# A change to a kernel

A Trainium2 kernel in raw Bass. Each change is traced through the code before it is run; then its result is given, and at the end why.

## The inputs

From the reference program:

~~~python
D_MODEL = 1024
BATCH = 1
SEQ = 256
DEPTH = 1
HEAD_DIM = 64
SWA_Q_HEADS = 8
SWA_KV_HEADS = 2
SWA_GROUP = SWA_Q_HEADS // SWA_KV_HEADS
WINDOW = 128
FOX_HEADS = 4
MLA_HEADS = 4
MLA_Q_RANK = 256
MLA_KV_RANK = 128
MLA_NOPE_DIM = 64
MLA_ROPE_DIM = 32
MLA_V_DIM = 64
ROPE_THETA = 10000.0
REL_BUCKETS = 32
REL_MAX_DIST = 128
D_FF = 2816
CONV_WIDTH = 3
Q_BLOCK = 128
EPS = 1e-6
NEG_INF = -1e30
SWA_WIDTH = SWA_Q_HEADS * HEAD_DIM
FOX_WIDTH = FOX_HEADS * HEAD_DIM
MLA_WIDTH = MLA_HEADS * MLA_V_DIM
MIX_WIDTH = SWA_WIDTH + FOX_WIDTH + MLA_WIDTH
SWA_COLS = (SWA_Q_HEADS + 2 * SWA_KV_HEADS) * HEAD_DIM
FOX_COLS = 3 * FOX_HEADS * HEAD_DIM + FOX_HEADS
MLA_COLS = MLA_Q_RANK + MLA_KV_RANK + MLA_ROPE_DIM
IN_COLS = SWA_COLS + FOX_COLS + MLA_COLS
MLA_QK_DIM = MLA_NOPE_DIM + MLA_ROPE_DIM
DEPTH_2 = 2
N_SB_HEADS = 8
N_MOBA_HEADS = 8
N_ATT_HEADS = N_SB_HEADS + N_MOBA_HEADS
ATT_W = N_ATT_HEADS * HEAD_DIM
SB_QBLOCK = 128
MOBA_BLOCK = 256
MOBA_TOPK = 3
NEG = -1e30
def setup_inputs(seed=0):
    out = dict(first_inputs(seed))
    for name, value in second_inputs(seed + 1).items():
        if name != "x":
            out[name + "_2"] = value
    return out
def setup_inputs(seed=0):
    import zlib
    import numpy as np
    out = dict(_drawn_inputs(seed))
    spreads = {}
    factors = {'swa_sinks': 3.27, 'conv_b': 2.961, 'ret_gn_2': 4.108}
    for name, (base, spread) in spreads.items():
        noise = np.random.default_rng([zlib.crc32(name.encode()), seed]).standard_normal(out[name].shape)
        drawn = base * np.exp(spread * noise) if base else spread * noise
        out[name] = __import__('jax').numpy.asarray(drawn.astype(out[name].dtype))
    for name, factor in factors.items():
        out[name] = (out[name] * factor).astype(out[name].dtype)
    return out
~~~

## The kernel

This version passes the check below. Parts that the changes do not touch are left out, as marked.

~~~python
import math
from contextlib import ExitStack
import concourse.bass as bass
import numpy as np
from concourse import mybir
F32 = mybir.dt.float32
F32R = mybir.dt.float32r
ACT = mybir.ActivationFunctionType
ALU = mybir.AluOpType
P = 128
S = 256
D = 1024
DT = D // P
FF = 2816
FT = FF // P
HALF = FT // 2
EPS = 1e-6
GN_EPS = 1e-5
NEG = -1e30
# ... lines 20 to 35 left out
UNIT_OF = {LAT0: 0, LAT1: 1, KA: 2, QA0: 3, ROWS0: 4, ROWS1: 4, MLA: 6, QA1: 10, QF: 11, KF: 12}
# ... lines 37 to 47 left out
        self.chunk0, self.unit0 = chunk0, unit0
# ... lines 49 to 69 left out
        ph = out[name] = Phase(name, n, kt, nb, per, chunk, unit)
# ... lines 71 to 76 left out
    for ph in ORDER:
# ... lines 78 to 87 left out
    for at, steps_, f in ADA_STEPS:
# ... lines 89 to 93 left out
COLS = {}
# ... lines 95 to 102 left out
ARENA = 17152
ADA0 = ARENA - 2 * CHUNK
EARLY = [("y", 2048), ("sq", 2048)]
# ... lines 106 to 108 left out
FFN = EARLY + [("u", 1024), ("g", 512), ("hid", 512)]
ATT2 = [("q", 2048), ("k", 2048), ("v", 2048)] + TAB2 + [("z", 384 * 8), ("s", 1152)]
RET = [("q", 2048), ("k", 2048), ("v", 4096)] + TAB3 + [("inner", 1536), ("t", 2048), ("sq", 1024), ("g", 2048), ("rb", S)]
# ... lines 112 to 122 left out
def steps(eng, n, lead, tail, body):
    lead = min(lead, n)
    trips = (n - lead - tail) // UNROLL
    if trips < 2:
        trips = 0
    for c in range(lead):
        body(Step(c))
    if trips:
        with eng.Fori(0, trips) as i:
            for j in range(UNROLL):
                body(Step(lead + j, i))
    for c in range(lead + trips * UNROLL, n):
        body(Step(c))
NORM_GROUPS = [[8], [2, 1], [4, 2], [2], [], [8], [], [8], [8], [8], [8], [8]]
PRE, LATENT, GROUP, GROUP_F, POST, FFNPRE, FFNPOST, L0, L0F, L1, L1F, FINAL = range(12)
# ... lines 138 to 140 left out
def nth(norm):
    return sum(bool(NORM_GROUPS[i]) for i in range(norm + 1))
# ... lines 143 to 152 left out
DEFERRED = (FFNPRE, L0, L0F, L1, L1F)
DEFERRED_CHUNKS = 3
ROW_STAGE = {FFNPRE: 0, L0: 1}
ZW = S + 2
def deferred_before(norm):
    return sum(i < norm for i in DEFERRED)
def additions(norm, n):
    if norm in (PRE, GROUP):
        return 0
    if norm in DEFERRED:
        return 5 if norm == L0F else 6
    return max(n - 1 - 3, 0)
def group_of(norm, k):
    at = 0
    for g, n in enumerate(NORM_GROUPS[norm]):
# ... lines 168 to 173 stand in the diff
FILL = 3
def build(nc, dram):
    ctx = ExitStack()
    with ctx:
        def sb(name, n, dt=F32, parts=P):
            return ctx.enter_context(nc.sbuf_tensor(name, [parts, n], dt))
        def sem(name):
            return ctx.enter_context(nc.semaphore(name))
# ... lines 182 to 185 left out
        hid_hi, hid_lo = sb("hid_hi", FT * S, F32R), sb("hid_lo", FT * S, F32R)
        x = sb("x", DT * S)
        cols = sb("cols", NCOLS)
        ident, ones = sb("ident", P), sb("ones", S)
# ... lines 190 to 192 left out
        diag = sb("diag", 6 * P)
# ... lines 194 to 207 left out
        e0, a1, ff, a2, rt = parts(EARLY), parts(ATT1), parts(FFN), parts(ATT2), parts(RET, ARENA)
# ... lines 209 to 215 left out
        def col(name, j, n=1, rows=P):
            o = COLS[name][0]
            return cols[0:rows, o + j:o + j + n]
        psum = [ctx.enter_context(nc.psum_tensor(f"psum{i}", [P, 512], F32)) for i in range(8)]
        lin, sco, tra, att = psum[0:2], psum[2:4], psum[4:6], psum[6:8]
# ... lines 221 to 224 left out
        def spread_bank(i, g):
            return {LATENT: side, GROUP: side, GROUP_F: turned[0], FFNPRE: att[1], L0: att[1]}.get(i, sco[1])[:, g * S:(g + 1) * S]
        Z_PRE = (hid_hi[:, (FT - DT) * S:], hid_lo[:, (FT - DT) * S:])
        rbc_pre = a1["pT"][:, 0:S]
        x_in = [sem(f"x_in{i}") for i in range(2)]
        cols_in, tab1_in, tab2_in, tab3_in = (sem(n) for n in ("cols_in", "tab1_in", "tab2_in", "tab3_in"))
        onehot_in, ident_in, band_out, bias_in, y_out = sem("onehot_in"), sem("ident_in"), sem("band_out"), sem("bias_in"), sem("y_out")
        raw_in = [sem(f"raw_in{i}") for i in range(RAW_SLOTS)]
        hi_ready, split_ready, half_done = sem("hi_ready"), sem("split_ready"), sem("half_done")
        row_done = sem("row_done")
        lin_free = [sem(f"lin_free{i}") for i in range(2)]
        mla_units, v_rows, gate_turned = sem("mla_units"), sem("v_rows"), sem("gate_turned")
        rows_done, row_sq, row_copied, row_ms, row_root, row_diag, row_turned, row_x = (sem(n) for n in (
            "rows_done", "row_sq", "row_copied", "row_ms", "row_root", "row_diag", "row_turned", "row_x"))
        settled_conv, settled_qk = sem("settled_conv"), sem("settled_qk")
        ada_in = [sem(f"ada_in{i}") for i in range(2)]
        ada_sum, ada_out, cond_in, cond_ready = (sem(n) for n in ("ada_sum", "ada_out", "cond_in", "cond_ready"))
        ones_filled, band_ps, band_ready = sem("ones_filled"), sem("band_ps"), sem("band_ready")
        sq_ready, ssum_ready, pre_added = sem("sq_ready"), sem("ssum_ready"), sem("pre_added")
        ms_ready, root_ready = sem("ms_ready"), sem("root_ready")
        diag_ready, rbc_ready, t_ready = sem("diag_ready"), sem("rbc_ready"), sem("t_ready")
        hh_ready, h_tiles, x_tiles = sem("hh_ready"), sem("h_tiles"), sem("x_tiles")
# ... lines 247 to 252 stand in the diff
            "rot_ready", "rot_done", "f_in", "f_ln", "f_ready"))
        scores, scores_read, exps, probs, trans, trans_out, pv, att_out, o_hi, o_tiles = (sem(n) for n in (
            "scores", "scores_read", "exps", "probs", "trans", "trans_out", "pv", "att_out", "o_hi", "o_tiles"))
        z_ready, z_masked, z_neg, z_exp, z_ln, lm_ready, z_sum, z_sticks, stick = (sem(n) for n in (
            "z_ready", "z_masked", "z_neg", "z_exp", "z_ln", "lm_ready", "z_sum", "z_sticks", "stick"))
        conv_in, conv_tap, gelu_ready, hid_ready, hid_hh, hid_tiles = (sem(n) for n in (
            "conv_in", "conv_tap", "gelu_ready", "hid_ready", "hid_hh", "hid_tiles"))
        ret_rot, ret_s, ret_inner, v_centred, ret_o, ret_sq, ret_added, ret_ssum, ret_ms, ret_root, ret_diag, ret_rbc = (
            sem(n) for n in ("ret_rot", "ret_s", "ret_inner", "v_centred", "ret_o", "ret_sq", "ret_added", "ret_ssum", "ret_ms",
                             "ret_root", "ret_diag", "ret_rbc"))
        ret_t, ret_y, ret_hh, ret_tiles, ret_first = (sem(n) for n in ("ret_t", "ret_y", "ret_hh", "ret_tiles", "ret_first"))
# ... lines 264 to 273 left out
        def v3(ap, n):
            return ap.rearrange("p (a b) -> p a b", a=n)
        def over(ap, n):
            return ap.unsqueeze(1).to_broadcast([ap.shape[0], n, ap.shape[1]])
# ... lines 278 to 281 left out
        NORM = {
# ... lines 283 to 297 left out
        Z_PARTS = {FFNPRE: ((0, DT, FT * S - DT * ZW),), L0: ((0, DT, 0),),
# ... lines 299 to 304 left out
        def z_cut(i, k, lo_, n=S):
            parts_ = Z_PARTS[i]
            first, _, at = parts_[0] if len(parts_) == 1 or k < parts_[0][1] else parts_[1]
            return Z_IN[i][lo_][:, bass.ds((k - first) * ZW + at, n)]
        def z_shift(i, lo_, part):
            first, end, at = Z_PARTS[i][part]
# ... lines 311 to 380 left out
        def start_bank(ph, c, b):
            first = (sco, tra) if ph.name in ("up", "qkv") else (tra, att)
# ... lines 383 to 399 left out
        def _(sp):
            for k in (0, DT // 2):
                cut = slice(k * S, (k + DT // 2) * S)
                sp.dma_start(x[:, cut], dram["x"][:, cut]).then_inc(x_in[2 * k // DT], 16)
                if k == 0:
                    sp.dma_start(cols[:, :], dram["cols"]).then_inc(cols_in, 16)
            def load_ada(step, f):
                slot = f(step.j) % 2
                if f(step.j) >= 2:
                    sp.wait_ge(ada_out, step.n(lambda c: f(c) - 1))
                sp.dma_start(ada_raw[slot], dram["ada"][bass.ds(step.n(lambda c: f(c) * P), P), :]).then_inc(ada_in[slot], 16)
            def weights_of(ph):
                def load(step):
                    chunk = ph.chunk0 + step.j
                    slot, n = chunk % RAW_SLOTS, ph.size(step.j)
                    if chunk >= RAW_SLOTS:
                        sp.wait_ge(split_ready, step.n(lambda c: 2 * (ph.chunk0 + c - RAW_SLOTS + 1)))
                    src = dram[ph.name][bass.ds(step.n(lambda c: c * P), P), 0:n]
                    if chunk == 0:
                        sp.dma_start(raw[0][:, 0:n // 2], src[:, 0:n // 2]).then_inc(first_in, 16)
                        sp.dma_start(raw[0][:, n // 2:n], src[:, n // 2:n]).then_inc(raw_in[0], 16)
                        return
                    sp.dma_start(raw[slot][:, 0:n], src).then_inc(raw_in[slot], 16)
                return load
            def phase(ph):
                load = weights_of(ph)
                def one(step):
                    load(step)
                    if ph.name == "w_in" and step.j == 1:
                        sp.dma_start(ident[:, :], dram["ident"]).then_inc(ident_in, 16)
                        sp.dma_start(onehot, dram["onehot"]).then_inc(onehot_in, 16)
                        sp.dma_start(cond_silu, dram["cond"]).then_inc(cond_in, 16)
                    if ph.name == "w_in" and step.j == 3:
                        sp.dma_start(arena[:, TAB1_AT:TAB1_AT + dram["tab1"].shape[1]], dram["tab1"]).then_inc(tab1_in, 16)
                    if ph.name == "up" and step.i is None and step.j == 5:
                        sp.wait_ge(h_tiles, tiles_before(FFNPRE))
                        sp.dma_start(arena[:, TAB2_AT:TAB2_AT + dram["tab2"].shape[1]], dram["tab2"]).then_inc(tab2_in, 16)
                    if ph.name == "gu1" and step.j == 9:
                        sp.wait_ge(h_tiles, tiles_before(FINAL))
                        sp.wait_ge(ada_out, ada_before("gu1", 0))
                        sp.dma_start(cond_silu, dram["cond"]).then_inc(cond_in, 16)
# ... lines 441 to 443 left out
                steps(sp, ph.n, *{"up": (10, 0), "gu0": (12, 1), "dn0": (6, 0), "gu1": (18, 0)}.get(ph.name, (4, 0)), one)
                for c in (ph.n - 2, ph.n - 1) if ph.name != "w_in" else ():
                    for m in range(ada_here(ph.name, c)):
                        load_ada(Step(c), lambda c, m=m: ada_before(ph.name, c) + m)
            for ph in ORDER:
                if ph.name == "gu0":
# ... lines 450 to 460 stand in the diff
            def add_squares(i):
                sq, k0 = NORM[i][1], 0
                for n in NORM_GROUPS[i]:
                    acc = sq[:, k0 * S:(k0 + 1) * S]
                    for k in range(k0 + 1, k0 + 1 + additions(i, n)):
                        pool.wait_ge(sq_ready, scaled_before(i) + k + 1)
                        if k > k0 + 1:
                            pool.wait_ge(sq_added, added[0])
                        nc.gpsimd.tensor_tensor(acc, acc, sq[:, k * S:(k + 1) * S], ALU.add).then_inc(sq_added, 1)
                        added[0] += 1
                    k0 += n
            def hidden(step):
# ... lines 473 to 479 left out
                nc.gpsimd.tensor_tensor(hid_lo[:, cut], hid, hid_hi[:, cut].bitcast(F32), ALU.subtract).then_inc(hid_tiles, 1)
            def remainder(base):
                def one(step):
# ... lines 483 to 493 left out
            pool.dma_start(v3(a1["bias"], 8), dram["band_skew"]).then_inc(bias_in, 16)
            def settle(i):
                pool.wait_ge(rbc_copied, deferred_before(i) + 1)
# ... lines 497 to 505 left out
            for i in range(len(NORM_GROUPS)):
                if i != PRE and NORM_GROUPS[i]:
                    add_squares(i)
                if i in DEFERRED:
                    settle(i)
                if i in (L0F, L1F):
                    steps(pool, FT, 2, 0, remainder(FT if i == L0F else 2 * FT))
                if i == L1:
                    for h in range(RET_H):
                        pool.wait_ge(ret_sq, 2 * h + 2)
                        nc.gpsimd.tensor_tensor(rt["sq"][:, 0:512], rt["sq"][:, 0:512], rt["sq"][:, 512:1024], ALU.add)\
# ... lines 517 to 522 stand in the diff
            def link(ins):
                chain[0] += 1
                ins.then_inc(act_chain, 1)
                act.wait_ge(act_chain, chain[0])
# ... lines 527 to 549 left out
            def root(i):
                n = 2 * len(NORM_GROUPS[i])
                act.wait_ge(ms_ready, nth(i))
# ... lines 553 to 566 left out
            nc.scalar.activation(busy[:, :], ones[:, :], ACT.Copy).then_inc(busy_ready, 1)
            act.wait_ge(cols_in, 16)
            for k in range(DT):
# ... lines 570 to 572 left out
                nc.scalar.activation(Z_PRE[0][:, cut], x[:, cut], ACT.Identity, scale=col("pre", k)).then_inc(pre_hi, 1)
# ... lines 574 to 580 left out
            nc.scalar.activation(band, tra[0][0:8, 0:BAND], ACT.Copy).then_inc(band_ready, 1)
# ... lines 582 to 585 left out
            act.wait_ge(rbc_ready, nth(PRE))
            nc.scalar.activation(rbc_pre, spread_bank(PRE, 0), ACT.Copy).then_inc(pre_rbc, 1)
# ... lines 588 to 609 left out
            def copy_pair(p):
                for h in range(2):
# ... lines 612 to 614 left out
                    nc.scalar.activation(a1["pT"][:, 384 * h:384 * h + 384], turned[h][:, 0:384], ACT.Copy).then_inc(trans_out, 1)
            def square_pair(p):
                act.wait_ge(att_out, p + 1)
                k = PAIR_TILE[p] * S
                nc.scalar.activation(a1["sq"][:, k:k + S], a1["mixed"][:, k:k + S], ACT.Square).then_inc(sq_ready, 1)
            def leave_features(c, to, scale=1.0):
                act.wait_ge(half_done, 2 * (c + 1))
                bank = lin[UNIT_OF[c] % 2]
# ... lines 623 to 665 left out
            nc.scalar.activation(a, a, ACT.Exp, scale=-1.0).then_inc(f_in, 1)
            leave_features(QA1, a1["qa"][:, 512:1024], qscale)
            act.wait_ge(f_in, 1)
            nc.scalar.activation(a, a, ACT.Ln, bias=ones[:, 0:1]).then_inc(f_ln, 1)
# ... lines 670 to 702 left out
            def row_squares(ph, i):
                stage = ROW_STAGE[i]
                for r in range(2):
                    for n in range(2):
# ... lines 707 to 711 left out
                        nc.scalar.activation(e0["sq"][:, (2 * r + n) * 512:(2 * r + n + 1) * 512], row_bank(ph, r, n)[:, :], ACT.Square,
                                             scale=D ** -0.5, accum_out=row_stat[:, at:at + 1]).then_inc(row_sq, 1)
# ... lines 714 to 781 left out
            def conv_start(step):
# ... lines 783 to 786 left out
                for s in range(2):
                    ins = nc.scalar.activation(
                        ff["u"][:, 512 * (j % 2) + S * s:512 * (j % 2) + S * s + S],
                        bank_of(ph, j)[:, S * s:S * s + S], ACT.Identity,
                        scale=at_col(step.n(lambda c: cw + 88 + 2 * (c - 1) + s)),
# ... lines 792 to 859 left out
            def qkv_unit(c):
                finished(ph, c)
                bank = lin[(ph.unit0 + c) % 2]
# ... lines 863 to 873 left out
            def stick_ln(n):
                act.wait_ge(z_exp, n + 1)
                nc.scalar.activation(of_head(a2["e"], n), of_head(a2["e"], n), ACT.Ln, bias=ones[:, 0:1]).then_inc(z_ln, 1)
# ... lines 877 to 879 left out
            def round_pair(j):
                act.wait_ge(pv, HEADS1 + 2 * j + 2)
                nc.scalar.activation(hid_hi[:, j * S:(j + 1) * S], att[(PAIRS1 + j) % 2][:, 0:S], ACT.Copy).then_inc(o_hi, 1)
# ... lines 883 to 890 left out
            def copy_moba(p):
                for h in range(2):
                    act.wait_ge(trans, HEADS1 + 2 * p + h + 1)
                    nc.scalar.activation(turned2(p, h), tra[h][:, 0:384], ACT.Copy).then_inc(trans_out, 1)
# ... lines 895 to 963 left out
            def swiglu(ph, norm):
# ... lines 965 to 984 left out
                def round_settled(c):
                    act.wait_ge(first_products, DEFERRED_CHUNKS * int(norm == L1F) + c + 1)
                    nc.scalar.activation(hid_hi[:, c * S:(c + 1) * S], ff["hid"][:, S * (c % 2):S * (c % 2) + S], ACT.Copy)\
# ... lines 988 to 992 left out
                round_settled(1)
                silu_settled(2)
                round_settled(2)
# ... lines 996 to 1001 stand in the diff
                    if step.i is None and step.j == 0 and norm in DEFERRED:
                        round_shift(norm)
                    if step.j >= 4 and step.j % 2 == 0:
                        square_unit(ph, norm, step.j // 2 - 2, step)
                steps(act, ph.n, 4, 1, one)
                square_unit(ph, norm, DT - 2)
# ... lines 1008 to 1013 stand in the diff
            hi(SPLIT_AHEAD[L1], ahead=1)
            start_deferred(L1)
            ph = PH["ret_in"]
            def ret_unit(c):
                bank = lin[(ph.unit0 + c) % 2]
                finished(ph, c)
                if c < 16:
# ... lines 1021 to 1025 left out
                    ins = nc.scalar.activation(v3(rt["v"], 2)[:, r, h * RET_DV:(h + 1) * RET_DV], bank[:, :], ACT.Copy,
                                               accum_out=v_sums[:, 2 * h + r:2 * h + r + 1])
                else:
# ... lines 1029 to 1031 left out
                    ins = nc.scalar.activation(rt["g"][:, j % 4 * 512:(j % 4 + 1) * 512], bank[:, :], ACT.Silu)
                leave(ins, ph.unit0 + c)
            def ret_squares(h):
                for m in range(2):
# ... lines 1036 to 1038 left out
                    nc.scalar.activation(rt["sq"][:, 512 * m:512 * m + 512], ret_bank(h)[m][:, :], ACT.Square).then_inc(ret_sq, 1)
            def ret_round(h):
                for m in range(2):
# ... lines 1042 to 1044 left out
                    nc.scalar.activation(hid_hi[:, t:t + 512], y, ACT.Copy).then_inc(ret_hh, 1)
# ... lines 1046 to 1070 left out
            hi(SPLIT_AHEAD[L1F], ahead=0)
            warm_root(L1F)
            square_unit(ph, L1F, ph.n - 1)
            hi(SPLIT_AHEAD[L1F], ahead=1)
# ... lines 1075 to 1081 stand in the diff
                nc.tensor.matmul(out, w[0], hc, start=start, stop=False, skip_group_check=True)
                nc.tensor.matmul(out, w[0], lc, start=False, stop=False, skip_group_check=True)
                return nc.tensor.matmul(out, w[1], hc, start=False, stop=stop, skip_group_check=True)
            def weights(chunk, step, ph):
# ... lines 1086 to 1090 left out
            def by_feature(ph, step, first_tiles=None, rhs=None, k0=lambda c: 0, midway=None, free=True):
                j = step.j
                f = lambda c: (c + ph.per_unit) // ph.per_unit - 1
                whi, wlo = weights(ph.chunk0 + j, step, ph)
                if j % ph.per_unit == 0 and free and not spare(ph, j):
                    unit_free(pe, ph, step, f)
                bank = bank_of(ph, f(j))
                r_hi, r_lo = rhs or (h_hi, h_lo)
                blocks = ph.nb * ph.kt
                cut2 = ph.halves(j)[1][0] // P
                order = [(b, k) for b in range(ph.nb) for k in range(ph.kt)]
                if first_tiles is not None:
                    order.sort(key=lambda o: o[1])
                half_at = 0
                for n, (b, k) in enumerate(order):
                    if midway and n == blocks // 2:
                        midway()
                    at = b * ph.kt + k
                    if at >= cut2 and half_at == 0:
                        half_at = 1
                        second_half(ph, step)
                    if first_tiles is not None and b == 0:
                        pe.wait_ge(first_tiles[0], first_tiles[1] + k + 1)
                    cut = slice(at * P, at * P + P)
                    t = slice((k0(j) + k) * S, (k0(j) + k + 1) * S)
                    first = n == 0 if first_tiles is not None else k == 0
                    ins = three(bank[:, b * S:(b + 1) * S], (whi[:, cut], wlo[:, cut]), r_hi[:, t], r_lo[:, t],
                                start=first and j % ph.per_unit == 0,
                                stop=(k == ph.kt - 1 and j % ph.per_unit == ph.per_unit - 1))
                    if at in (cut2 - 1, blocks - 1):
                        ins.then_inc(half_done, 1)
            def by_wide_row(ph, c, midway=None, rhs=(h_hi, h_lo), k0=0, hooks={}):
                weights_of = weights(ph.chunk0 + c, Step(c), ph)
                whi, wlo = weights_of
                first, c0 = c % 2 == 0, c - c % 2
                for r in range(2):
                    if midway and r:
                        midway()
                    bank = lin[(ph.unit0 + c0 + r) % 2]
                    if first:
                        unit_free(pe, ph, Step(c0 + r), lambda c: c)
                    for k in range(4):
# ... lines 1133 to 1136 left out
                        w = slice(k * 512, (k + 1) * 512)
                        t = (k0 + k + 4 * (c % 2)) * S + r * P
                        nc.tensor.matmul(bank[:, :], rhs[0][:, t:t + P], whi[:, w], start=first and k == 0, stop=False,
                                         skip_group_check=True)
                        nc.tensor.matmul(bank[:, :], rhs[0][:, t:t + P], wlo[:, w], start=False, stop=False, skip_group_check=True)
                        ins = nc.tensor.matmul(bank[:, :], rhs[1][:, t:t + P], whi[:, w], start=False, stop=not first and k == 3,
                                               skip_group_check=True)
                        if r == 1 and k in (1, 3):
                            ins.then_inc(half_done, 1)
                        elif r == 0 and k == 3 and not first:
                            ins.then_inc(row_done, 1)
# ... lines 1148 to 1154 stand in the diff
                    gathered = additions(i, n)
                    added += gathered
                    todo = [k0] + list(range(k0 + 1 + gathered, k0 + n))
# ... lines 1158 to 1164 stand in the diff
                        for r in range(2):
                            ins = nc.tensor.matmul(sums_bank(i)[:, 2 * g + r:2 * g + r + 1], sq[:, k * S + r * P:k * S + r * P + P], ones[:, 0:1],
# ... lines 1167 to 1173 stand in the diff
                        pe.wait_ge(diag_ready, 2 * (groups_before(i) + g) + r + 1)
# ... lines 1175 to 1185 stand in the diff
            keep_busy(34)
            pe.wait_ge(cols_in, 16)
            pe.wait_ge(ones_filled, 1)
            def bias_band():
                pe.wait_ge(onehot_in, 16)
                nc.tensor.matmul(tra[0][0:8, 0:BAND], col("rel", 0, 8, BUCKETS + 1), onehot, start=True, stop=True).then_inc(band_ps, 1)
# ... lines 1192 to 1195 left out
            def features(ph, c, bank, nb, kt, rhs=(h_hi, h_lo), first_tiles=None, hooks={}, by_tile=True):
# ... lines 1197 to 1215 left out
            def value_rows(c, after):
                whi, wlo = weights(ph.chunk0 + c, Step(c), ph)
                for r in range(2):
                    bank = lin[r]
# ... lines 1220 to 1236 left out
            def score_pair(p):
# ... lines 1238 to 1241 left out
                last = len(ways[0]) - 1
# ... lines 1243 to 1270 left out
            def sum_pair(p):
# ... lines 1272 to 1275 left out
                    ins = nc.tensor.matmul(side[:, g:g + 1], a1["sq"][:, k * S + r * P:k * S + r * P + P], ones[:, 0:1],
                                           start=p == 0 and r == 0, stop=p == EARLY_MIXED - 1 and r == 1, skip_group_check=True)
                if p == EARLY_MIXED - 1:
                    ins.then_inc(ssum_ready, 1)
# ... lines 1280 to 1282 left out
            def rotate_keys():
# ... lines 1284 to 1286 left out
                rotate(tra[0], a1["perm"], a1["kr"]).then_inc(rot_ready, 1)
# ... lines 1288 to 1375 left out
            def by_rows(ph, c, ready=None):
                whi, wlo = weights(ph.chunk0 + c, Step(c), ph)
                last = c == ph.n - 1
# ... lines 1379 to 1383 left out
                for k, r, n in order:
# ... lines 1385 to 1392 left out
                    bank, w = row_bank(ph, r, n), slice(k * D + n * 512, k * D + (n + 1) * 512)
# ... lines 1394 to 1445 left out
            def deferred_phase(name, i, sums_at, rhs=None, k0=lambda c: 0, spread_at=0):
# ... lines 1447 to 1449 left out
                hooks = {sums_at: lambda: sums(i)}
                start_chunk(ph, 0, i, {} if i in ROW_STAGE else hooks)
                start_chunk(ph, 1, i, {spread_at: lambda: spread(i), **(hooks if i in ROW_STAGE else {})})
# ... lines 1453 to 1455 left out
                if i != L0:
                    by_feature(ph, Step(3), (h_tiles, tiles_before(i)), rhs=rhs, k0=k0, free=False)
            def swiglu_phase(name, i, sums_at, spread_at=0):
                ph = PH[name]
                deferred_phase(name, i, sums_at, spread_at=spread_at)
                steps(pe, ph.n, 8, 1, lambda s: by_feature(ph, s) if s.i is not None or s.j >= 4 else None)
            def down_phase(name, base):
                ph = PH[name]
# ... lines 1464 to 1471 stand in the diff
                pe.wait_ge(hid_tiles, 2 * c + 2)
                by_rows(ph, c)
            turn_rows(ph, L0)
# ... lines 1475 to 1571 left out
            def out_part(c, tiles, hooks={}):
                whi, wlo = weights(ph.chunk0 + c, Step(c), ph)
                first, last = tiles[0] == 0, tiles[-1] == DT - 1
                bank, cut2 = lin[(ph.unit0 + c) % 2], ph.halves(c)[1][0] // P
# ... lines 1576 to 1633 left out
                        ins = nc.tensor.matmul(ssum[:, r:r + 1], rt["sq"][:, f * S + r * P:f * S + r * P + P], ones[:, 0:1],
                                               start=f == 0 and r == 0, stop=f == 1 and r == 1, skip_group_check=True)
# ... lines 1636 to 1663 left out
        def _(dve):
            chain = [0]
# ... lines 1666 to 1669 left out
            tt, stt, ts = nc.vector.tensor_tensor, nc.vector.scalar_tensor_tensor, nc.vector.tensor_scalar
            def lo(chunk, step=None, ph=None, ahead=None):
                if chunk >= CHUNKS or chunk in SPLIT_AHEAD.values() and ahead is None:
                    return
                of, c = phase_of(chunk)
                at = (lambda f: f(chunk)) if step is None else (lambda f: step.n(lambda c: f(ph.chunk0 + c + 1)))
                s = chunk % SPLIT_SLOTS
                for half, (a, b) in enumerate(of.halves(c)):
                    if ahead in (0, 1) and half != ahead:
                        continue
                    dve.wait_ge(hi_ready, at(lambda k: 2 * k + half + 1))
                    tt(w_lo[s][:, a:b], raw[chunk % RAW_SLOTS][:, a:b], w_hi[s][:, a:b].bitcast(F32), ALU.subtract)\
                        .then_inc(split_ready, 1)
# ... lines 1683 to 1701 left out
            def scale_tile(i, k):
                src, _, tmp, gain_ = NORM[i][:4]
                cut = slice(k * S, (k + 1) * S)
                return stt(tmp[:, cut], src[:, cut], gain_(k), spread_bank(i, group_of(i, k)), ALU.mult, ALU.mult)
# ... lines 1706 to 1756 left out
            def piece(step, f):
                slot = f(step.j) % 2
                sums, o = ada_sums[:, 2 * slot:2 * slot + 2], COLS["ada_b"][0]
# ... lines 1760 to 1773 left out
            for k in range(DT):
# ... lines 1775 to 1778 left out
                stt(Z_PRE[1][:, cut], x[:, cut], col("pre", k), Z_PRE[0][:, cut].bitcast(F32), ALU.mult, ALU.subtract).then_inc(pre_tiles, 1)
# ... lines 1780 to 1782 left out
            sq = e0["sq"]
# ... lines 1784 to 1788 left out
            tt(sq[:, 0:S], sq[:, 0:S], sq[:, S:2 * S], ALU.add).then_inc(pre_added, 1)
# ... lines 1790 to 1795 left out
            def rotary(n, tile, cos, sin, nt):
# ... lines 1797 to 1801 left out
                tt(tile, tile, tmp, ALU.add).then_inc(rot_done, 1)
            ROT_BANK = [tra[0], side] + att + att
            ROT_TMP = [a1["f_q"], a1["f_k"]] + [a2["rot"]] * 4
            def score_pair(p):
                for h in range(2):
# ... lines 1807 to 1812 left out
                    first = NEG * 3 if head["sink"] is None else head["sink"]
# ... lines 1814 to 1817 left out
            def weigh_pair(p):
                dve.wait_ge(exps, 2 * p + 2)
                total, part = pair_stats(p, "sum"), pair_stats(p, "part")
# ... lines 1821 to 1841 left out
            def scale_pre(k):
                cut = slice(k * S, (k + 1) * S)
                stt(e0["y"][:, cut], x[:, cut], col("pre", k), rbc_pre, ALU.mult, ALU.mult).then_inc(t_ready, 1)
            scale_pre(0)
            for k in range(DT):
# ... lines 1847 to 1850 left out
                tt(hl[:, cut], e0["y"][:, cut], hh[:, cut].bitcast(F32), ALU.subtract).then_inc(h_tiles, 1)
# ... lines 1852 to 1888 left out
            ts(a1["f_k"], g, col("fsel", 2), col("fsel", 3), ALU.mult, ALU.add).then_inc(f_ready, 1)
# ... lines 1890 to 1910 left out
            def gain(i):
# ... lines 1912 to 1915 left out
                stt(gscale[:, 8 * n:8 * n + 8], mod[:, at:at + 8], 1.0, col("norms2", 8 * n, 8), ALU.add, ALU.mult).then_inc(gain_ready, 1)
                dve.wait_ge(gain_ready, n + 1)
            def shift_rest(i, part=0):
                dve.wait_ge(z_shift_hi, z_parts_before(i) + part + 1)
                tt(z_shift(i, 1, part), shifts(i, part), z_shift(i, 0, part).bitcast(F32), ALU.subtract).then_inc(z_shift_lo, 1)
            def norm_deferred(i):
# ... lines 1922 to 1925 left out
                if i in ROW_STAGE:
                    lo(ph.chunk0 + 2)
                _, _, tmp, gain_, shift, hi_, lo_ = NORM[i]
                dve.wait_ge(rbc_copied, deferred_before(i) + 1)
                def scale(k):
                    cut = slice(k * S, (k + 1) * S)
                    stt(tmp[:, cut], x[:, cut], gain_(k), rbc_copy(i), ALU.mult, ALU.mult).then_inc(t_ready, 1)
                def rest_of(k):
                    cut = slice(k * S, (k + 1) * S)
                    dve.wait_ge(hh_ready, tiles_before(i) + k + 1)
                    if shift(k) is None:
                        ins = tt(lo_[:, cut], tmp[:, cut], hi_[:, cut].bitcast(F32), ALU.subtract)
# ... lines 1938 to 1951 stand in the diff
            norm_deferred(FFNPRE)
            ph = PH["up"]
            cw = COLS["conv_w"][0]
            def taps(step):
                j = step.j - 1
                bank = bank_of(ph, j)
                dve.wait_ge(conv_in, step.n(lambda c: c))
                for back in (1, 2):
                    for s in range(2):
# ... lines 1961 to 1964 left out
                        ins = stt(u[:, back:S], bank[:, S * s:S * s + S - back], w, u[:, back:S], ALU.mult, ALU.add)
# ... lines 1966 to 2041 left out
            def stick_mask(n):
                dve.wait_ge(z_ready, n + 1)
                tt(of_head(a2["z"], n), stick_bank(n), a2["strict"], ALU.add).then_inc(z_masked, 1)
# ... lines 2045 to 2052 left out
            def stick_rest(n):
                dve.wait_ge(z_sum, n + 1)
                tt(of_head(a2["z"], n), stick_bank(n), of_head(a2["z"], n), ALU.add).then_inc(z_sticks, 1)
            def rotate_heads(r):
                rotary(2 + r, rotated(r), a2["cos"], a2["sin"], 2)
            def pair_to_split(j):
                dve.wait_ge(o_hi, j + 1)
                cut = slice(j * S, (j + 1) * S)
                tt(hid_lo[:, cut], att[(PAIRS1 + j) % 2][:, 0:S], hid_hi[:, cut].bitcast(F32), ALU.subtract).then_inc(o_tiles, 1)
# ... lines 2062 to 2071 left out
            def weigh_moba(p):
                dve.wait_ge(exps, HEADS1 + 2 * p + 2)
                part = pair_stats(p, "part")
# ... lines 2075 to 2144 left out
            def swiglu(ph, base, i):
                def one(step):
# ... lines 2147 to 2166 left out
            def down(ph, layer, i=None):
                out = residual_units(ph, layer, 5)
                def one(step):
                    last = step.i is None and step.j == ph.n - 1
# ... lines 2171 to 2195 left out
            def ret_rotary(c):
                bank = v3(lin[(ph.unit0 + c) % 2][:, :], 2)
                to = v3(rt["q" if c < 4 else "k"][:, c % 4 * 512:c % 4 * 512 + 512], 2)
                rot = v3(rt["rot"], 2)
                if c < DEFERRED_CHUNKS:
                    dve.wait_ge(settled, 2 * DEFERRED_CHUNKS * deferred_before(L1) + 2 * c + 2)
                    dve.wait_ge(ret_rot, turns.index(c))
                    for by, out_ in (("cos", to), ("sin", rot)):
                        for b in range(2):
                            ins = stt(out_[:, b, :], settled_tile(L1, c, b), shift_sum(L1, c, b), rt[by], ALU.add, ALU.mult)
                    ins.then_inc(ret_first, 1)
                    dve.wait_ge(ret_first, c + 1)
                else:
                    dve.wait_ge(half_done, 2 * (ph.chunk0 + c + 1))
                    link(tt(to, bank, over(rt["cos"], 2), ALU.mult))
                    leave(tt(rot, bank, over(rt["sin"], 2), ALU.mult), ph.unit0 + c)
                    dve.wait_ge(lin_free[(ph.unit0 + c) % 2], (ph.unit0 + c) // 2 + 1)
                tt(to[:, 0, :], to[:, 0, :], rot[:, 1, :], ALU.subtract)
                tt(to[:, 1, :], to[:, 1, :], rot[:, 0, :], ALU.add).then_inc(ret_rot, 1)
# ... lines 2215 to 2226 left out
            def ret_rstd(h):
# ... lines 2228 to 2233 left out
                else:
                    dve.wait_ge(rbc_ready, nth(L1))
                for r in range(2):
                    ts(diag[:, r * P:(r + 1) * P], ident[:, :], st[:, 24 + r:25 + r], -0.5, ALU.mult, ALU.mult).then_inc(ret_diag, 1)
            def ret_scale(h):
# ... lines 2239 to 2242 left out
                for m in range(2):
                    dve.wait_ge(ret_o, 2 * h + m + 1)
                    t = rt["t"][:, D * (h % 2) + 512 * m:D * (h % 2) + 512 * m + 512]
                    ins = tt(v3(t, 2), v3(ret_bank(h)[m][:, :], 2), over(rt["rb"], 2), ALU.mult)
                ins.then_inc(ret_t, 1)
            def ret_gate(h):
# ... lines 2249 to 2251 left out
                for m in range(2):
                    units_done(dve, ph.unit0 + 16 + 2 * h + m + 1)
                    for f in (2 * m, 2 * m + 1):
                        cut = slice(f * S, (f + 1) * S)
                        ins = stt(t[:, cut], t[:, cut], col("gn", 4 * h + f), g[:, cut], ALU.mult, ALU.mult)
                    ins.then_inc(ret_y, 1)
                for m in range(2):
                    to = slice((4 * h + 2 * m) * S, (4 * h + 2 * m) * S + 512)
# ... lines 2260 to 2269 stand in the diff
                    ret_centre(at_centre(c))
                if at_rstd(c) is not None:
                    ret_rstd(at_rstd(c))
# ... lines 2273 to 2291 left out
            z_rest(L1F, ph, ph.n - 1)
            norm_deferred(L1F)
            swiglu(PH["gu1"], 2 * FT, L1F)
            down(PH["dn1"], 1)
# ... lines 2296 to 2303 stand in the diff
    zero, full = np.zeros((P, P), f32), np.ones((P, P), f32)
    causal = np.where(query <= key, 0.0, NEG).astype(f32)
    mask = np.concatenate([causal, zero, causal], 1)
    earlier = (key < query).astype(f32)
# ... lines 2308 to 2402 left out
    at = [D * part + D // 2 * kind for kind in range(2) for part in range(2)]
# ... lines 2404 to 2432 left out
def program(nc, arrays):
# ... lines 2434 to 2436 left out
    rows = nc.dram_tensor("band_rows", (P, 8 * BAND), F32, kind="Internal")
# ... lines 2438 to 2449 left out
~~~

## The check

Each version is built for the chip and then run in the instruction-level simulator with its race detector on. The run must end, and the outputs must be finite and agree with the reference within bounds. A version can fail by a data race, a semaphore race, a deadlock, NaN or inf, wrong values, a read of memory that it has not written, or a refusal by the build. The simulator fills memory that was never written with NaN and refuses most reads of bytes that still belong to an earlier tile. The race detector takes semaphore waits and drains, with what follows from them, as order. Queue order serves between TensorE's matmuls and transposes, except in the row-tile case below; on another engine it does not order a compute instruction's write after an earlier compute instruction's read, whatever the distance. It also counts as data races, when nothing orders them, two engines on one PSUM bank and 32-partition quadrant, reads included; two matmuls from different row tiles of one tiling mode into one bank and quadrant; and two Pool instructions in which different Q7 cores both read or both write the same 16 partitions, the cores being counted from each operand's start partition. A wait on an engine's compute instruction covers its earlier compute instructions. Most reads of SBUF or PSUM bytes last written under another tensor's name are refused, padding included.

## Change 1, to the kernel above

~~~diff
--- before.py
+++ after.py
@@ -168,6 +168,7 @@
         if k < at + n:
             return g
         at += n
+FINAL_SPLIT = 6
 HEADS1, HEADS2 = 16, 8
 SB_HEADS, STICK = 8, 4
 PAIR_TILE = [0, 1, 4, 5, 2, 3, 6, 7]
@@ -247,6 +248,7 @@
         gain_ready, z_shift_hi, z_shift_lo, z_hh, z_tiles = (sem(n) for n in ("gain_ready", "z_shift_hi", "z_shift_lo", "z_hh", "z_tiles"))
         rbc_copied, first_left, settled, first_products = (sem(n) for n in ("rbc_copied", "first_left", "settled", "first_products"))
         sq_added, busy_ready = sem("sq_added"), sem("busy_ready")
+        x_gains, pool_tiles, rbc_twin = sem("x_gains"), sem("pool_tiles"), sem("rbc_twin")
         first_in, pre_hi, pre_tiles, pre_rbc = sem("first_in"), sem("pre_hi"), sem("pre_tiles"), sem("pre_rbc")
         dve_chain, act_chain = sem("dve_chain"), sem("act_chain")
         rot_ready, rot_done, f_in, f_ln, f_ready = (sem(n) for n in (
@@ -450,11 +452,14 @@
                     sp.wait_ge(o_tiles, 8)
                     sp.dma_start(arena[:, TAB3_AT:TAB3_AT + dram["tab3"].shape[1]], dram["tab3"]).then_inc(tab3_in, 16)
                 phase(ph)
-            for k in (0, DT // 2):
-                sp.wait_ge(x_tiles, k + DT // 2)
-                cut = slice(k * S, (k + DT // 2) * S)
+            for k in range(0, DT, 2):
+                if k < FINAL_SPLIT:
+                    sp.wait_ge(x_tiles, k + 2)
+                else:
+                    sp.wait_ge(pool_tiles, k + 2 - FINAL_SPLIT)
+                cut = slice(k * S, (k + 2) * S)
                 sp.dma_start(dram["out"][:, cut], e0["y"][:, cut]).then_inc(y_out, 16)
-            sp.wait_ge(y_out, 32)
+            sp.wait_ge(y_out, 16 * DT // 2)
         @block.gpsimd
         def _(pool):
             added = [0]
@@ -517,6 +522,12 @@
                             .then_inc(ret_added, 1)
                 if i == FFNPRE:
                     steps(pool, PH["up"].n, 2, 1, hidden)
+                if i == FINAL:
+                    pool.wait_ge(x_gains, DT)
+                    pool.wait_ge(rbc_copied, len(DEFERRED) + 1)
+                    for k in range(FINAL_SPLIT, DT):
+                        cut = slice(k * S, (k + 1) * S)
+                        nc.gpsimd.tensor_tensor(e0["y"][:, cut], e0["y"][:, cut], e0["sq"][:, 0:S], ALU.mult).then_inc(pool_tiles, 1)
         @block.scalar
         def _(act):
             chain = [0]
@@ -996,6 +1007,9 @@
                 steps(act, ph.n, 10 if ph.name == "gu1" else 8, 1, step_)
                 silu(Step(ph.n))
                 round_hid(Step(ph.n), 1, ph.unit0)
+            def by_final_gain(k):
+                cut = slice(k * S, (k + 1) * S)
+                nc.scalar.activation(e0["y"][:, cut], x[:, cut], ACT.Identity, scale=col("final", k)).then_inc(x_gains, 1)
             def down(ph, norm):
                 def one(step):
                     hi(ph.chunk0 + step.j + 1, step if step.i is not None else None, ph)
@@ -1008,6 +1022,9 @@
                 if norm in SPLIT_AHEAD:
                     hi(SPLIT_AHEAD[norm], ahead=0)
                 warm_root(norm)
+                if norm == FINAL:
+                    for k in range(DT - 1):
+                        by_final_gain(k)
                 square_unit(ph, norm, DT - 1)
             swiglu(PH["gu0"], L0F)
             down(PH["dn0"], L1)
@@ -1075,7 +1092,10 @@
             start_deferred(L1F)
             swiglu(PH["gu1"], L1F)
             down(PH["dn1"], FINAL)
+            by_final_gain(DT - 1)
             root(FINAL)
+            act.wait_ge(rbc_twin, 1)
+            nc.scalar.activation(e0["sq"][:, 0:S], tra[0][:, 0:S], ACT.Copy).then_inc(rbc_copied, 1)
         @block.tensor
         def _(pe):
             def three(out, w, hc, lc, start, stop):
@@ -1148,7 +1168,7 @@
             def keep_busy(n, bank=tra[1]):
                 for _ in range(n):
                     nc.tensor.matmul(bank[:, 0:S], busy[:, 0:P], busy[:, :], start=True, stop=True)
-            def sums(i, wait=0, bank=tra[1]):
+            def sums(i, wait=0, bank=tra[1], first=True, last=True):
                 sq, k0, added = NORM[i][1], 0, gathered_before(i)
                 keep_busy(wait, bank)
                 for g, n in enumerate(NORM_GROUPS[i]):
@@ -1158,7 +1178,7 @@
                     if i == PRE:
                         todo = [0]
                         pe.wait_ge(pre_added, 1)
-                    for k in todo:
+                    for k in todo[:-1] * first + todo[-1:] * last:
                         pe.wait_ge(sq_ready, scaled_before(i) + k + 1)
                         if gathered and k == k0:
                             pe.wait_ge(sq_added, added)
@@ -1167,7 +1187,8 @@
                                                    start=k == 0 and r == 0, stop=k0 + n == norm_tiles(i) and k == todo[-1] and r == 1,
                                                    skip_group_check=True)
                     k0 += n
-                ins.then_inc(ssum_ready, 1)
+                if last:
+                    ins.then_inc(ssum_ready, 1)
             def spread(i):
                 for g in range(len(NORM_GROUPS[i])):
                     for r in range(2):
@@ -1175,11 +1196,13 @@
                         at = slice((2 * g + r) * P, (2 * g + r + 1) * P)
                         ins = nc.tensor.matmul(spread_bank(i, g)[:, r * P:(r + 1) * P], ones[:, 0:P], diag[:, at], start=True, stop=True)
                 ins.then_inc(rbc_ready, 1)
-            def norm(i, wait=8, chain=14, tiles=8, bank=tra[1]):
-                sums(i, wait, bank)
+            def norm(i, wait=8, chain=14, bank=tra[1]):
+                sums(i, wait, bank, first=False)
                 keep_busy(chain, bank)
                 spread(i)
-                keep_busy(tiles, bank)
+                for r in range(2):
+                    ins = nc.tensor.matmul(tra[0][:, r * P:(r + 1) * P], ones[:, 0:P], diag[:, r * P:(r + 1) * P], start=True, stop=True)
+                ins.then_inc(rbc_twin, 1)
             def rotate(bank, perm, src):
                 return nc.tensor.matmul(bank[:, 0:S], perm, src, start=True, stop=True)
             pe.wait_ge(busy_ready, 1)
@@ -1464,8 +1487,9 @@
                 def one(step):
                     if step.i is None and step.j < 2:
                         pe.wait_ge(hid_tiles, base + HALF * (step.j + 1))
-                    by_feature(ph, step, rhs=(hid_hi, hid_lo), k0=lambda c: HALF * (c % 2))
-                steps(pe, ph.n, 4, 0, one)
+                    by_feature(ph, step, rhs=(hid_hi, hid_lo), k0=lambda c: HALF * (c % 2),
+                               midway=(lambda: sums(FINAL, last=False)) if name == "dn1" and step.i is None and step.j == ph.n - 1 else None)
+                steps(pe, ph.n, 4, 4 if name == "dn1" else 0, one)
             swiglu_phase("up", FFNPRE, 1, 8)
             ph = PH["down"]
             for c in range(ph.n):
@@ -1938,14 +1962,14 @@
                     else:
                         ins = stt(lo_[:, cut], tmp[:, cut], shift(k), hi_[:, cut].bitcast(F32), ALU.add, ALU.subtract)
                     ins.then_inc(h_tiles, 1)
-                at = {1: (3, 0), 3: (3, 1), 6: (4, 0)} if i in ROW_STAGE else {1: (2, 0), 3: (2, 1), 4: (3, 0), 5: (3, 1), 6: (4, 0)}
+                at = {1: [(3, 0)], 3: [(3, 1)], 6: [(4, 0)]} if i in ROW_STAGE else {1: [(2, 0)], 3: [(2, 1)], 4: [(3, 0), (3, 1)], 6: [(4, 0)]}
                 scale(0)
                 for k in range(DT):
                     if k + 1 < DT:
                         scale(k + 1)
                     rest_of(k)
-                    if k in at:
-                        lo(ph.chunk0 + at[k][0], ahead=at[k][1])
+                    for c, part in at.get(k, ()):
+                        lo(ph.chunk0 + c, ahead=part)
                 lo(ph.chunk0 + 4, ahead=1)
             row_copies(PH["w_out"], FFNPRE)
             row_residual(PH["w_out"], FFNPRE, lambda k: col("post", k))
@@ -2260,10 +2284,13 @@
                     dve.wait_ge(ret_hh, 2 * h + m + 1)
                     tt(hid_lo[:, to], t[:, 512 * m:512 * m + 512], hid_hi[:, to].bitcast(F32), ALU.subtract).then_inc(ret_tiles, 2)
             for c in range(4, ph.n + 1):
+                if c == 8:
+                    ret_rotary(7)
                 if c < ph.n:
                     lo(ph.chunk0 + c + 1)
                 for n in ROTATE_AT.get(c, ()):
-                    ret_rotary(n)
+                    if n != 7:
+                        ret_rotary(n)
                 if c in AT_DECAY:
                     ret_decay(AT_DECAY[c])
                 if at_centre(c) is not None:
@@ -2296,8 +2323,10 @@
             units_done(dve, PH["dn1"].unit0 + PH["dn1"].units)
             rstd(FINAL)
             dve.wait_ge(rbc_ready, nth(FINAL))
-            for k in range(DT):
-                scale_tile(FINAL, k).then_inc(x_tiles, 1)
+            for k in range(0, FINAL_SPLIT, 2):
+                dve.wait_ge(x_gains, k + 2)
+                y = v3(e0["y"][:, k * S:(k + 2) * S], 2)
+                tt(y, y, over(spread_bank(FINAL, 0), 2), ALU.mult).then_inc(x_tiles, 2)
 def tables():
     f32 = np.float32
     key, query = np.arange(P)[:, None], np.arange(P)[None, :]
~~~

### Trace

1. The diff, in order.
- `FINAL_SPLIT = 6`; new semaphores `x_gains`, `pool_tiles`, `rbc_twin`.
- SP: the output leaves in four DMAs of two tiles; tiles 0-5 wait on `x_tiles`, 6-7 on `pool_tiles`; the `y_out` end value changes.
- Pool: at FINAL it multiplies `y` tiles 6, 7 by `sq[:, 0:S]`.
- ACT: `by_final_gain(k)` writes `y` from `x`; after `root(FINAL)`, `tra[0]` is copied into `sq[:, 0:S]`, with an increment of `rbc_copied`.
- PE: `sums` gains `first`/`last`; `norm` drops `tiles` and adds a twin spread into `tra[0]`; `dn1`'s last chunk runs the early sums midway, and the loop tail becomes 4.
- DVE: the second half of chunk 3's `lo` moves from k = 5 to k = 4 for non-row norms; `ret_rotary(7)` goes ahead of the `lo` at c = 8; the final scaling becomes three paired multiplies.

2. SP counts. For k = 0, 2, 4 the waits are `x_tiles` 2, 4, 6. DVE loops over `range(0, 6, 2)`, each `.then_inc(x_tiles, 2)`, giving 2, 4, 6. For k = 6 the wait is `pool_tiles` 8 - 6 = 2, and Pool increments at k = 6 and 7. Four DMAs raise `y_out` by 64, and `16 * DT // 2` is 64. A full total on a shared DMA semaphore is the safe wait. This closes.

3. ACT's gain writes. Is x final when `by_final_gain(0..6)` runs? They follow `square_unit(ph, norm, DT - 2)`, which squares tile 6 and so must already wait for it; its body is left out. Tile 7's gain follows `square_unit(ph, norm, DT - 1)`. The operands are SBUF with a [P,1] scale, the same form as `Z_PRE`'s activation. Does an older reader of `y` remain? The L1F normalised tiles were read by DVE and ACT before gu1's products, and dn1's residual tiles come after those on every chain: PE dn1 waits `hid_tiles`, which comes from the swiglu. So the writes are ordered behind those reads.

4. Split sums. `additions(FINAL, 8)` is 8 - 1 - 3 = 4, so Pool folds tiles 1-4 into tile 0 and `todo` is [0, 5, 6, 7]. The midway call takes [0, 5, 6] and `norm` takes [7]. List times bool gives the list or an empty one. Start is at k = 0, r = 0, in the midway call; stop is at k = 7, r = 1, in the second; `ssum_ready` is raised only then, once. The `sq_added` wait sits at k = 0, so the acc is read only after Pool's four additions.

5. Does `keep_busy(wait, bank)` between the two parts clear the open sum? It writes `tra[1]` with start=True. The Trainium skill's PSUM page says such a matmul clears the written-bits of the whole bank in the quadrants it writes, so a sum in `tra[1]` would lose its first part. The definition of `sums_bank` and the call of `norm` are left out. With the default bank, the existing `keep_busy(chain, bank)` ran after `sums` while DVE read the sums in `rstd`; that bank being the sums bank would have been a PE/DVE bank conflict in the passing kernel. So the two banks differ unless the unseen call says otherwise.

6. Can the midway sums deadlock? PE stops at block 5 of 11 in the last chunk and waits `sq_ready` for tile 6. dn1 takes two chunks a unit, eight units; tile 6 is complete two chunks earlier. ACT's square of tile 6 comes after `steps`, whose last trip asks for the split of the chunk after dn1's end; DVE's twin function returns on `chunk >= CHUNKS`. Pool's additions need only tiles 0-4. None of this waits for unit 7 in the printed lines; the residual schedule on DVE is left out. With tail 4, the last chunk is always a Python step with `step.i` None, so the condition is met exactly once. A loop of fewer than two trips would be fully unrolled, with the same result. The other accumulation open at that moment is unit 7's in `lin`, and the sums bank being `lin` is not shown.

7. Twin spread. It reads `diag[:, 0:256]`, already awaited in `spread` through `diag_ready`. It writes `tra[0]`, whose late users were the settled first chunks of gu1; their readers precede the rounded hidden tiles, Pool's remainder, and `hid_tiles`, on which PE waits in dn1. DVE meanwhile reads `sco[1]`, the default of `spread_bank`, so there is no shared bank. `rbc_twin` becomes 1 if `norm` is called once; other callers are left out, but a `norm` with `first=False` suits only the group whose early part was summed.

8. ACT's copy to `sq[:, 0:S]`. Is the old acc still being read? PE read it in the midway sums, before the twin on the same queue; ACT waits `rbc_twin`, and a wait covers earlier PE instructions. Pool's write of the acc was awaited by PE through `sq_added`, so it is ordered too. `rbc_copied`: five deferred norms give 5, as `settle` waits `deferred_before(i) + 1`; FINAL makes 6, equal to `len(DEFERRED) + 1`. Pool then reads the whole row spread from SBUF, not PSUM, so the GpSimd rule holds.

9. Pool's multiplies. `x_gains` 8 covers all gains. Tiles 6 and 7 are disjoint from DVE's 0-5. Both instructions start at partition 0 with all 128, so each Q7 core stays on its own partitions. `y` is updated element by element in place.

10. DVE's pairs. k = 0 waits `x_gains` 2, k = 4 waits 6. One operand is SBUF, the other PSUM broadcast by `over`, as in `ret_scale`; at most one PSUM input. `rbc_ready` is awaited first. The value is x times gain times the spread, the former product.

11. `lo(chunk 3, half 1)` at k = 4. At that point DVE has issued `scale` through tile 5; formerly, at k = 5, through tile 6. Could ACT put the matching `hi` behind the rounding of tile 6? That would cycle: ACT waits `t_ready` for tile 6, DVE waits `hi_ready`. ACT's order is left out; an `hi` placed after tile 5 or earlier is satisfied. For row norms the same half is taken at k = 3 with `scale` through 4. The printed lines show no cycle; the doubt remains.

12. `ret_rotary(7)` at c = 8. It waits chunk 7's `half_done`; chunk 7's split was requested by `lo(chunk0 + c + 1)` at c = 6, and chunk 8's at c = 7, so neither needs the delayed `lo` of chunk 9. Its write of `rot` comes after a `link` wait, which covers earlier readers of `rot` on DVE. Other entries of `ROTATE_AT` at 8 are left out; if 7 was not first there, the `turns` counts would shift. No printed line shows that.

13. Weighing. No certain fault was found. The riskiest new access is ACT's overwrite of `sq[:, 0:S]`, closed by `act.wait_ge(rbc_twin, 1)`. The remaining doubts are the ACT order behind step 11 (deadlock), the rotation order of step 12, and the sums bank of step 5. The forecast is a pass.

Verdict before the run: it passes the check (chance of passing: 77 in 100).

### Result

The version passed the check. It also gave the right result on a Trainium2 chip.

## Why change 1 passed

A near version failed with a data race:

~~~text
PsumBankConflict: PSUM bank conflict (core 0): DVE READ(psum3) and the earlier Activation READ(psum3) both use PSUM bank 3, partitions 0-31, and nothing orders them: the earlier instruction is Activation instruction #940 and engine DVE is only synchronized with Activation instructions through #939.
Prior Instruction I-3311 : ACT Activation wait:S[rbc_ready]>=10 out=[dt.float32@arena_set+2048:[[17152, 128], [1, 256]]] in=[dt.float32@psum3_set:[[512, 128], [1, 256]], 0, 1, 0] func=ActivationFunctionType.Copy  update:S[rbc_copied]++1
[cut]
~~~

From that version to this one:

~~~diff
--- before.py
+++ after.py
@@ -249,5 +249,5 @@
         rbc_copied, first_left, settled, first_products = (sem(n) for n in ("rbc_copied", "first_left", "settled", "first_products"))
         sq_added, busy_ready = sem("sq_added"), sem("busy_ready")
-        x_gains, pool_tiles = sem("x_gains"), sem("pool_tiles")
+        x_gains, pool_tiles, rbc_twin = sem("x_gains"), sem("pool_tiles"), sem("rbc_twin")
         first_in, pre_hi, pre_tiles, pre_rbc = sem("first_in"), sem("pre_hi"), sem("pre_tiles"), sem("pre_rbc")
         dve_chain, act_chain = sem("dve_chain"), sem("act_chain")
@@ -1095,6 +1095,6 @@
             by_final_gain(DT - 1)
             root(FINAL)
-            act.wait_ge(rbc_ready, nth(FINAL))
-            nc.scalar.activation(e0["sq"][:, 0:S], spread_bank(FINAL, 0), ACT.Copy).then_inc(rbc_copied, 1)
+            act.wait_ge(rbc_twin, 1)
+            nc.scalar.activation(e0["sq"][:, 0:S], tra[0][:, 0:S], ACT.Copy).then_inc(rbc_copied, 1)
         @block.tensor
         def _(pe):
@@ -1197,9 +1197,11 @@
                         ins = nc.tensor.matmul(spread_bank(i, g)[:, r * P:(r + 1) * P], ones[:, 0:P], diag[:, at], start=True, stop=True)
                 ins.then_inc(rbc_ready, 1)
-            def norm(i, wait=8, chain=14, tiles=8, bank=tra[1]):
+            def norm(i, wait=8, chain=14, bank=tra[1]):
                 sums(i, wait, bank, first=False)
                 keep_busy(chain, bank)
                 spread(i)
-                keep_busy(tiles, bank)
+                for r in range(2):
+                    ins = nc.tensor.matmul(tra[0][:, r * P:(r + 1) * P], ones[:, 0:P], diag[:, r * P:(r + 1) * P], start=True, stop=True)
+                ins.then_inc(rbc_twin, 1)
             def rotate(bank, perm, src):
                 return nc.tensor.matmul(bank[:, 0:S], perm, src, start=True, stop=True)
~~~

The riskiest point is the final norm's spread, which two engines now need. DVE multiplies tiles 0-5 by `over(spread_bank(FINAL, 0), 2)`. ACT copies the spread to SBUF for Pool, which cannot read PSUM.

The default in `spread_bank` puts FINAL's spread in `sco[1]`, which is `psum3`. The near version's ACT copy waited on `rbc_ready` at `nth(FINAL)`, which is 10, and read `psum3` too. DVE waited for the same value, so nothing ordered the two readers. The message names that copy (wait `rbc_ready>=10`, input `psum3`, output at arena + 2048, the start of `sq`). Its DVE side is cut, but is likely one of the new paired `tt` reads.

The passing version has PE form the spread again in `tra[0]`, bank 4, and raise `rbc_twin`. ACT waits `act.wait_ge(rbc_twin, 1)` and reads only `tra[0]`. DVE and ACT can then read together on different banks.

The deciding rule is stated by the check and by the Trainium skill's PSUM page: two engines may not be in one bank and quadrant at once, two reads included. That page reports measured ScalarE-with-VectorE read collisions on trn2. The near version on a chip: not run.

The trace in hindsight. Step 7 decided it, with "DVE meanwhile reads `sco[1]`" against the twin in `tra[0]`; step 8 adds the `rbc_twin` wait. The closing step ranks the overwrite of `sq` as riskiest, while the near run failed on the bank of the copy's source.

No step's conclusion is false. Step 10's comparison with `ret_scale` is wrong in one detail: there `over` broadcasts the SBUF operand `rt["rb"]`, and the PSUM operand is not broadcast.

Steps 3, 5, 6, 7, 11 and 12 rested partly on left-out lines: `square_unit`, `sums_bank`, the residual schedule, the earlier users of `tra[0]` and the callers of `norm`, ACT's order and `ROTATE_AT`. The simulator pass settles their doubts about deadlock, rotation order and sums bank for the check, and the right result on the chip is reported separately.

To carry over. When a change gives a second engine a PSUM value that another engine already reads, check that the two reads are ordered or use different banks, since two unordered reads of one bank and quadrant collide too.
